# A change to a kernel

A Trainium2 kernel in Tile for eight cores. Each change is traced through the code before it is run; then its result is given, and at the end why.

## The inputs

From the reference program:

~~~python
D_MODEL = 2048
BATCH = 1
SEQ = 256
DEPTH = 1
SG_GROUPS = 8
SG_GROUP_DIM = 128
SG_WIDTH = SG_GROUPS * SG_GROUP_DIM
SG_CHUNK = 128
N_HEADS = 8
N_KV_HEADS = 2
HEAD_DIM = 128
Q_PER_KV = N_HEADS // N_KV_HEADS
Q_WIDTH = N_HEADS * HEAD_DIM
KV_WIDTH = N_KV_HEADS * HEAD_DIM
WINDOW = 128
BLOCK = 128
ROPE_THETA = 500000.0
ROT_DIM = HEAD_DIM // 4
N_BRANCHES = 2
D_FF = 5632
CONV_WIDTH = 3
EPS = 1e-6
MASK_VALUE = -1e30
IN_WIDTH = 2 * SG_WIDTH + Q_WIDTH + 2 * KV_WIDTH + N_BRANCHES * D_MODEL
kernel_name = "hybrid_sgmlp_swa_sink_convffn_block"
_drawn_inputs = setup_float32
def setup_float32(seed: int = 0) -> dict:
    key = jax.random.key(0)
    ks = jax.random.split(key, 20)
    f32 = jnp.float32
    def nrm(k, shape, scale):
        return jax.random.normal(k, shape, f32) * scale
    def gain(k, n):
        return 1.0 + 0.05 * jax.random.normal(k, (DEPTH, n), f32)
    return {
        "x": nrm(ks[0], (BATCH, SEQ, D_MODEL), 1.0),
        "norm_mix_pre": gain(ks[1], D_MODEL),
        "w_in": nrm(ks[2], (DEPTH, D_MODEL, IN_WIDTH), D_MODEL ** -0.5),
        "sg_ln_g": gain(ks[3], SG_WIDTH),
        "sg_ln_b": nrm(ks[4], (DEPTH, SG_WIDTH), 0.02),
        "sg_w": nrm(ks[5], (DEPTH, SG_GROUPS, SG_CHUNK, SG_CHUNK), SG_CHUNK ** -0.5),
        "sg_b": 1.0 + nrm(ks[6], (DEPTH, SG_GROUPS, SG_CHUNK), 0.05),
        "attn_sink": nrm(ks[7], (DEPTH, N_HEADS), 1.0),
        "w_branch_a": nrm(ks[8], (DEPTH, SG_WIDTH, D_MODEL), SG_WIDTH ** -0.5),
        "w_branch_b": nrm(ks[9], (DEPTH, Q_WIDTH, D_MODEL), Q_WIDTH ** -0.5),
        "w_out": nrm(ks[10], (DEPTH, D_MODEL, D_MODEL), D_MODEL ** -0.5),
        "norm_mix_post": gain(ks[11], D_MODEL),
        "norm_ffn_pre": gain(ks[12], D_MODEL),
        "w_up": nrm(ks[13], (DEPTH, D_MODEL, 2 * D_FF), D_MODEL ** -0.5),
        "conv_w": nrm(ks[14], (DEPTH, CONV_WIDTH, 2 * D_FF), CONV_WIDTH ** -0.5),
        "conv_b": nrm(ks[15], (DEPTH, 2 * D_FF), 0.01),
        "w_down": nrm(ks[16], (DEPTH, D_FF, D_MODEL), D_FF ** -0.5),
        "norm_ffn_post": gain(ks[17], D_MODEL),
    }
def setup_float32(seed=0):
    import zlib
    import numpy as np
    out = dict(_drawn_inputs(seed))
    spreads = {}
    factors = {'sg_ln_b': 5.192, 'attn_sink': 42.656, 'conv_b': 6.996}
    for name, (base, spread) in spreads.items():
        noise = np.random.default_rng([zlib.crc32(name.encode()), seed]).standard_normal(out[name].shape)
        drawn = base * np.exp(spread * noise) if base else spread * noise
        out[name] = __import__('jax').numpy.asarray(drawn.astype(out[name].dtype))
    for name, factor in factors.items():
        out[name] = (out[name] * factor).astype(out[name].dtype)
    return out
def setup_inputs():
    return {k: jnp.asarray(v).astype(jnp.bfloat16) for k, v in setup_float32(0).items()}
~~~

## The kernel

This version passes the check below.

~~~python
import numpy as np
import ml_dtypes
from concourse import mybir
import concourse.bass as bass
ALL = ("core_a", "core_b", "hbm")
BF = mybir.dt.bfloat16
F32 = mybir.dt.float32
AF = mybir.ActivationFunctionType
OP = mybir.AluOpType
AX = mybir.AxisListType
ET = mybir.EngineType
P = 128
D = 2048
KD = 16
FF = 5632
FC = 704
EPS = 1e-6
def input_shard_spec():
    return {
        "sg_ln_g": (None, ALL),
        "sg_ln_b": (None, ALL),
        "sg_w": (None, ALL, None, None),
        "sg_b": (None, ALL, None),
        "attn_sink": (None, ALL),
        "w_branch_a": (None, None, ALL),
        "w_branch_b": (None, None, ALL),
        "w_out": (None, None, ALL),
        "norm_mix_post": (None, ALL),
        "w_down": (None, None, ALL),
        "norm_ffn_post": (None, ALL),
    }
def _tables():
    pos = np.arange(256, dtype=np.float32)
    inv = np.float32(500000.0) ** (-np.arange(0, 32, 2, dtype=np.float32) / np.float32(32))
    ang = pos[:, None] * inv[None, :].astype(np.float32)
    cos, sin = np.cos(ang), np.sin(ang)
    c = np.concatenate([cos, cos], 1)
    s = np.concatenate([-sin, sin], 1)
    rope = np.stack([c, s], 1).reshape(2, 128, 64).transpose(1, 0, 2).astype(np.float32)
    i = np.arange(128)
    m0 = np.where(i[None, :] > i[:, None], -1e30, 0.0)
    m1 = np.where(i[None, :] < i[:, None], -1e30, 0.0)
    cb = np.concatenate([np.eye(128), m0, m1, np.ones((128, 1))], 1).astype(ml_dtypes.bfloat16)
    cf = np.concatenate([np.eye(128), np.ones((128, 128)), rope.reshape(128, 128), np.full((128, 2), -0.5)], 1)
    return np.ascontiguousarray(cb), np.ascontiguousarray(cf.astype(np.float32))
def kernel(tc, ins, outs):
    nc = tc.nc
    V, A, G, T, S = nc.vector, nc.scalar, nc.gpsimd, nc.tensor, nc.sync
    ds = bass.ds
    cb_np, cf_np = _tables()
    cb_d = nc.inline_tensor(cb_np, name="const_b")
    cf_d = nc.inline_tensor(cf_np, name="const_f")
    w_in, w_up = ins["w_in"], ins["w_up"]
    x_d = ins["x"][0]
    with (
        tc.sbuf_pool(name="sb", bufs=1) as sb,
        tc.psum_pool(name="ps", bufs=8) as psp,
        nc.allow_non_contiguous_dma(reason="column slices"),
    ):
        def st(shape, dt, name, tag=None):
            return sb.tile(shape, dt, name=name, tag=tag or name)
        def bank(shape, dt=F32, name="bank"):
            return psp.tile(shape, dt, name=name, tag="bank")
        xt = [st([P, 2, D], BF, "xt")][0]
        x_r = x_d.rearrange("(t p) d -> p t d", p=P)
        cb = st([P, 385], BF, "cb")
        cf = st([P, 386], F32, "cf")
        S.dma_start(out=cb[:], in_=cb_d[:, :])
        for c, eng in ((0, S), (1, A), (2, S), (3, A)):
            eng.dma_start(out=xt[:, :, c * 512:(c + 1) * 512], in_=x_r[:, :, c * 512:(c + 1) * 512])
        ident, mask0, mask1, ones1 = cb[:, 0:128], cb[:, 128:256], cb[:, 256:384], cb[:, 384:385]
        identf, onesf, rope, mhalf = cf[:, 0:128], cf[:, 128:256], cf[:, 256:384].rearrange("p (t c) -> p t c", t=2), cf[:, 384:386]
        va = st([32, P], BF, "va")
        G.dma_start(out=va[0:16, :], in_=ins["norm_mix_pre"][0].rearrange("(r c) -> r c", c=P))
        G.dma_start(out=va[16:32, :], in_=ins["norm_ffn_pre"][0].rearrange("(r c) -> r c", c=P))
        A.dma_start(out=cf[:], in_=cf_d[:, :])
        ps_ = S.partition_id()
        pg = G.partition_id()
        pv = V.partition_id()
        wtm = [st([P, 8, 320], BF, f"wtm{j}") for j in range(2)]
        wu = st([P, KD, P], BF, "wu")
        wg = [st([P, KD, 256], BF, f"wg{b}") for b in range(2)]
        win_r = w_in[0].rearrange("(k p) c -> p k c", p=P)
        for j in range(2):
            ks = slice(j * 8, j * 8 + 8)
            S.dma_start(out=wtm[j][:, :, 0:128], in_=win_r[:, ks, ds(ps_ * 128 + 1024, 128)])
            S.dma_start(out=wtm[j][:, :, 128:256], in_=win_r[:, ks, ds(ps_ * 128 + 2048, 128)])
            S.dma_start(out=wtm[j][:, :, 256:320], in_=win_r[:, ks, ds(ps_ * 64 + 3072, 64)])
        S.dma_start(out=wu[:], in_=win_r[:, :, ds(ps_ * 128, 128)])
        for b in range(2):
            S.dma_start(out=wg[b][:], in_=win_r[:, :, ds(ps_ * 256 + (3584 + 2048 * b), 256)])
        wbr = [st([P, 8, 256], BF, f"wbr{b}") for b in range(2)]
        S.dma_start(out=wbr[0][:], in_=ins["w_branch_a"][0].rearrange("(k p) c -> p k c", p=P))
        S.dma_start(out=wbr[1][:], in_=ins["w_branch_b"][0].rearrange("(k p) c -> p k c", p=P))
        wo = st([P, KD, 256], BF, "wo")
        S.dma_start(out=wo[:], in_=ins["w_out"][0].rearrange("(k p) c -> p k c", p=P))
        lng = st([P, 2, P], BF, "lng")
        G.dma_start(out=lng[:, 0, :], in_=ins["sg_ln_g"][0:1, :].partition_broadcast(P))
        G.dma_start(out=lng[:, 1, :], in_=ins["sg_ln_b"][0:1, :].partition_broadcast(P))
        sgw = st([P, P], BF, "sgw")
        G.dma_start(out=sgw[:], in_=ins["sg_w"][0, 0])
        sgb = st([1, P], BF, "sgb")
        G.dma_start(out=sgb[:], in_=ins["sg_b"][0])
        sinkb = st([P, 1], BF, "sinkb")
        G.dma_start(out=sinkb[:], in_=ins["attn_sink"][0:1, 0:1].partition_broadcast(P))
        g3b = st([P, 256], BF, "g3b")
        G.dma_start(out=g3b[:], in_=ins["norm_ffn_post"][0:1, :].partition_broadcast(P))
        vb = st([48, P], BF, "vb")
        G.dma_start(out=vb[0:2, :], in_=ins["norm_mix_post"][0].rearrange("(r c) -> r c", c=P))
        G.dma_start(out=vb[2:4, :], in_=ins["norm_ffn_pre"][0, ds(pg * 256, 256)].rearrange("(r c) -> r c", c=P))
        for gv_, off in ((0, 0), (1, FF)):
            for j in range(3):
                o = 4 + (gv_ * 4 + j) * 5
                G.dma_start(out=vb[o:o + 5, :], in_=ins["conv_w"][0, j, ds(pg * FC + off, 640)].rearrange("(r c) -> r c", c=P))
                G.dma_start(out=vb[44 + j:45 + j, gv_ * 64:gv_ * 64 + 64], in_=ins["conv_w"][0, j:j + 1, ds(pg * FC + (off + 640), 64)])
            o = 4 + (gv_ * 4 + 3) * 5
            G.dma_start(out=vb[o:o + 5, :], in_=ins["conv_b"][0, ds(pg * FC + off, 640)].rearrange("(r c) -> r c", c=P))
            G.dma_start(out=vb[47:48, gv_ * 64:gv_ * 64 + 64], in_=ins["conv_b"][0:1, ds(pg * FC + (off + 640), 64)])
        rc = st([P, 8, 2, 34], F32, "rc")
        aTa = st([P, 8, 256], BF, "aTa")
        bTa = [st([P, 8, P], BF, f"bTa{h}") for h in range(2)]
        ma = [st([P, 8, 2, P], BF, f"ma{h}") for h in range(2)]
        ya = [st([P, 8, 2, P], BF, f"ya{h}") for h in range(2)]
        sa = [st([P, 8, 4], F32, f"sa{h}") for h in range(2)]
        flat = "p r t c -> p r (t c)"
        acta = [st([P, 8, 256], BF, f"acta{i}") for i in range(3)]
        own = [t[:] for t in acta]
        acta = own + [ma[0][:].rearrange(flat), ma[1][:].rearrange(flat), aTa[:]]
        fsa = [st([P, 8, 1], F32, f"fsa{h}") for h in range(2)]
        oa = [ya[h][:].rearrange(flat) for h in range(2)]
        shared = [rc[:], aTa[:], *[t[:] for t in bTa + ma + ya + sa + fsa], *own]
        with tc.collective(replica_groups=[list(range(8))], shared_outs=shared, sems=28) as cc:
            sems = iter(cc.sems)
            def ag(dst, src, pat="R p f -> S p R f"):
                sem = next(sems)
                inc = cc.remote_dma_broadcast_einops(dst, src, remote_sem=sem, repeat=pat)
                cc.wait_inc(sem, inc, acquire=[dst])
            body(nc, tc, cc, ag, st, bank, locals(), ins, outs)
def body(nc, tc, cc, ag, st, bank, L, ins, outs):
    V, A, G, T, S = nc.vector, nc.scalar, nc.gpsimd, nc.tensor, nc.sync
    ds = bass.ds
    xt, cb, va, vb, wtm, wu, wg, wbr, wo = (L[k] for k in ("xt", "cb", "va", "vb", "wtm", "wu", "wg", "wbr", "wo"))
    ident, mask0, mask1, ones1, identf, onesf, rope, mhalf = (
        L[k] for k in ("ident", "mask0", "mask1", "ones1", "identf", "onesf", "rope", "mhalf"))
    lng, sgw, sgb, sinkb, g3b, pv = (L[k] for k in ("lng", "sgw", "sgb", "sinkb", "g3b", "pv"))
    rc, aTa, bTa, ma, ya, sa, acta, fsa, oa = (L[k] for k in ("rc", "aTa", "bTa", "ma", "ya", "sa", "acta", "fsa", "oa"))
    def rsq(out, in_):
        G.tensor_tensor(out, in_, mhalf[:, 0:in_.shape[1]], OP.pow)
    gps = bank([P, 32], BF)
    T.transpose(gps[:], va[:], ident[0:32, 0:32])
    gc = st([P, 32], F32, "gc")
    V.tensor_copy(gc[:], gps[:])
    g0c, g2c = gc[:, 0:16], gc[:, 16:32]
    hT = st([P, KD, 256], BF, "hT")
    xTr = st([P, KD, 256], BF, "xTr")
    for q in range(4):
        xp = bank([P, 4, 256], BF)
        for k in range(4):
            for t in range(2):
                kk = q * 4 + k
                T.transpose(xp[:, k, t * 128:(t + 1) * 128], xt[:, t, kk * 128:(kk + 1) * 128], ident)
        if q % 2 == 0:
            V.tensor_tensor(hT[:, q * 4:q * 4 + 4, :], xp[:], g0c[:, q * 4:q * 4 + 4].unsqueeze(2).to_broadcast([P, 4, 256]), OP.mult)
            A.copy(xTr[:, q * 4:q * 4 + 4, :], xp[:])
        else:
            for k in range(4):
                A.mul(hT[:, q * 4 + k, :], xp[:, k, :], g0c[:, q * 4 + k:q * 4 + k + 1])
            V.tensor_copy(xTr[:, q * 4:q * 4 + 4, :], xp[:])
    sx = st([P, 2], F32, "sx")
    jk = [st([P, 2, 2, 256], F32, "jka"), st([P, 2, 2, 256], F32, "jkb")]
    junk = st([P, 256], BF, "junk")
    A.activation(jk[0][:].bitcast(BF), xt[:, 0, :], AF.Square, accum_out=sx[:, 0:1])
    V.scalar_tensor_tensor(jk[1][:].bitcast(BF), xt[:, 1, :], 1.0, xt[:, 1, :], OP.mult, OP.mult, accum_out=sx[:, 1:2])
    mx = st([P, 2], F32, "mx")
    V.tensor_scalar(mx[:], sx[:], 1.0 / D, EPS, OP.mult, OP.add)
    rx = st([P, 2], F32, "rx")
    rsq(rx[:], mx[:])
    xo = st([P, 2, 256], BF, "xo")
    V.tensor_copy(xo[:], xt[:, :, ds(pv * 256, 256)])
    wup_r = ins['w_up'][0].rearrange("(k p) c -> p k c", p=P)
    wupg = [st([P, KD, 384], BF, "wupg0"), st([P, KD, 256], BF, "wupg1", "xt")]
    wupv = [st([P, KD, 384], BF, "wupv0"), st([P, KD, 256], BF, "wupv1")]
    wmix = st([P, KD, P], BF, "wmix")
    S.dma_start(out=wupg[0][:], in_=wup_r[:, :, ds(L['ps_'] * FC, 384)])
    S.dma_start(out=wupv[0][:], in_=wup_r[:, :, ds(L['ps_'] * FC + FF, 384)])
    S.dma_start(out=wupg[1][:], in_=wup_r[:, :, ds(L['ps_'] * FC + 384, 256)])
    S.dma_start(out=wupv[1][:], in_=wup_r[:, :, ds(L['ps_'] * FC + (FF + 384), 256)])
    S.dma_start(out=wmix[:, :, 0:64], in_=wup_r[:, :, ds(L['ps_'] * FC + 640, 64)])
    S.dma_start(out=wmix[:, :, 64:128], in_=wup_r[:, :, ds(L['ps_'] * FC + (FF + 640), 64)])
    tm = [bank([P, 320]) for _ in range(2)]
    for k in range(KD):
        for t in range(2):
            T.matmul(tm[t][:], hT[:, k, t * 128:(t + 1) * 128], wtm[k // 8][:, k % 8, :], start=(k == 0), stop=(k == KD - 1))
    gv = st([P, 2, P], F32, "gv")
    kvs = st([P, 2, 34], F32, "kvs")
    kvb = kvs[:].bitcast(BF)
    qs = st([P, 2, P], F32, "qs")
    for t in range(2):
        A.activation(gv[:, t, :], tm[t][:, 0:128], AF.Gelu_apprx_tanh, scale=rx[:, t:t + 1], accum_out=kvs[:, t, 32:33])
        A.activation(junk[:, 0:128], gv[:, t, :], AF.Square, accum_out=kvs[:, t, 33:34])
        V.tensor_scalar(kvb[:, t, 0:64], tm[t][:, 256:320], rx[:, t:t + 1], None, OP.mult)
    ag(rc[:], kvs[:], "R p t f -> S p R t f")
    for t in range(2):
        V.tensor_scalar(qs[:, t, :], tm[t][:, 128:256], rx[:, t:t + 1], None, OP.mult)
    def rowbc(dst_ps, r_col, name):
        dg = st([P, P], F32, name)
        V.tensor_scalar(dg[:], identf, r_col, None, OP.mult)
        T.matmul(dst_ps, onesf, dg[:], start=True, stop=True)
    rbp = bank([P, 2, P])
    for t in range(2):
        rowbc(rbp[:, t, :], rx[:, t:t + 1], f"dgx{t}")
    rbc = st([P, 256], F32, "rbc")
    V.tensor_copy(rbc[:], rbp[:].rearrange("p t c -> p (t c)"))
    def rope_apply(src, dst, name):
        t1 = st([P, 2, 32], F32, name + "1")
        t2 = st([P, 2, 32], F32, name + "2")
        V.tensor_tensor(t1[:], src[:, :, 0:32], rope[:, :, 0:32], OP.mult)
        V.tensor_tensor(t2[:, :, 0:16], src[:, :, 16:32], rope[:, :, 32:48], OP.mult)
        V.tensor_tensor(t2[:, :, 16:32], src[:, :, 0:16], rope[:, :, 48:64], OP.mult)
        V.tensor_tensor(dst[:, :, 0:32], t1[:], t2[:], OP.add)
        V.tensor_copy(dst[:, :, 32:128], src[:, :, 32:128])
    def tr2(src, name):
        pt = bank([P, 2, P], BF)
        for t in range(2):
            T.transpose(pt[:, t, :], src[:, t, :], ident)
        o = st([P, 256], BF, name)
        V.tensor_copy(o[:], pt[:].rearrange("p t c -> p (t c)"))
        return o
    pu = bank([P, 256])
    for k in range(KD):
        T.matmul(pu[:], L["wu"][:, k, :], hT[:, k, :], start=(k == 0), stop=(k == KD - 1))
    zu = st([P, 256], F32, "zu")
    V.tensor_tensor(zu[:], pu[:], rbc[:], OP.mult)
    uT = st([P, 256], BF, "uT")
    A.activation(uT[:], zu[:], AF.Gelu_apprx_tanh)
    qb = st([P, 2, P], BF, "qb")
    rope_apply(qs, qb, "rq")
    qT = tr2(qb, "qT")
    wTp = bank([P, P], BF)
    T.transpose(wTp[:], sgw[:], ident)
    wT = st([P, P], BF, "wT")
    V.tensor_copy(wT[:], wTp[:])
    sinkf = st([P, 2], F32, "sinkf")
    V.tensor_copy(sinkf[:, 0:1], sinkb[:])
    V.tensor_scalar(sinkf[:, 1:2], sinkb[:], -1.0, None, OP.mult)
    rcb = rc[:].bitcast(BF)
    ln = st([P, 2, 2], F32, "ln")
    V.tensor_reduce(ln[:], rc[:, :, :, 32:34].rearrange("p r t s -> p t s r"), AX.X, OP.add)
    V.tensor_scalar(ln[:], ln[:], 1.0 / 1024, None, OP.mult)
    mu2 = st([P, 2], F32, "mu2")
    V.tensor_tensor(mu2[:], ln[:, :, 0], ln[:, :, 0], OP.mult)
    var = st([P, 2], F32, "var")
    V.scalar_tensor_tensor(var[:], ln[:, :, 1], EPS, mu2[:], OP.add, OP.subtract)
    rl = st([P, 2], F32, "rl")
    rsq(rl[:], var[:])
    kq = st([P, 2, P], BF, "kq")
    hb = (pv // 4) * 2
    hv = hb + 4
    kr = st([P, 2, 2, 64], BF, "kr")
    V.tensor_copy(kr[:].rearrange("p t r c -> p r t c"), rcb[:, ds(hb, 2), :, 0:64])
    rope_apply(kr[:].rearrange("p t r c -> p t (r c)"), kq, "rk")
    kT = tr2(kq, "kT")
    vv = st([P, 2, 2, 64], BF, "vv")
    V.tensor_copy(vv[:].rearrange("p t r c -> p r t c"), rcb[:, ds(hv, 2), :, 0:64])
    SC = float(128 ** -0.5)
    bT = [st([P, P], BF, f"bT{h}") for h in range(2)]
    for h in range(2):
        sp = bank([P, 256])
        T.matmul(sp[:], qT[:, h * 128:(h + 1) * 128], kT[:], start=True, stop=False)
        T.matmul(sp[:, (1 - h) * 128:(2 - h) * 128], ident, mask0 if h == 0 else mask1, start=False, stop=True)
        rm = st([P, 1], F32, f"rm{h}")
        V.reduce_max(rm[:], sp[:], AX.X)
        nm = st([P, 1], F32, f"nm{h}")
        V.tensor_scalar(nm[:], rm[:], -SC, sinkf[:, 1:2], OP.mult, OP.min)
        pr = st([P, 256], BF, f"pr{h}")
        dn = st([P, 2], F32, f"dn{h}")
        A.activation(pr[:], sp[:], AF.Exp, bias=nm[:], scale=SC, accum_out=dn[:, 0:1])
        A.activation(dn[:, 1:2], sinkf[:, 0:1], AF.Exp, bias=nm[:])
        rd = st([P, 1], F32, f"rd{h}")
        V.tensor_tensor(rd[:], dn[:, 0:1], dn[:, 1:2], OP.add)
        V.reciprocal(rd[:], rd[:])
        V.tensor_scalar(pr[:], pr[:], rd[:], None, OP.mult)
        pT = bank([P, 2, P], BF)
        for kt in range(2):
            T.transpose(pT[:, kt, :], pr[:, kt * 128:(kt + 1) * 128], ident)
        pTs = st([P, 2, P], BF, f"pTs{h}")
        V.tensor_copy(pTs[:], pT[:])
        bp = bank([P, P])
        for kt in range(2):
            T.matmul(bp[:], vv[:, kt].rearrange("p r c -> p (r c)"), pTs[:, kt, :], start=(kt == 0), stop=(kt == 1))
        A.copy(bT[h][:], bp[:])
        ag(bTa[h][:], bT[h][:])
    aT = st([P, 256], BF, "aT")
    vz = bank([P, 2, P])
    onr = st([1, P], BF, "onr")
    V.memset(onr[:], 1.0)
    for t in range(2):
        vn = st([P, P], BF, f"vn{t}")
        V.tensor_scalar(vn[:], gv[:, t, :], ln[:, t, 0:1], rl[:, t:t + 1], OP.subtract, OP.mult)
        V.tensor_tensor(vn[:], vn[:], lng[:, 0, :], OP.mult)
        V.tensor_tensor(vn[:], vn[:], lng[:, 1, :], OP.add)
        T.matmul(vz[:, t, :], vn[:], wT[:], start=True, stop=False)
        T.matmul(vz[:, t, :], onr[:], sgb[:], start=False, stop=True)
    V.tensor_tensor(aT[:], vz[:].rearrange("p t c -> p (t c)"), uT[:], OP.mult)
    ag(aTa[:], aT[:])
    th = []
    zgt = st([P, 2, 2, 256], F32, "zgt", "jkb")
    gbt = st([P, 4, 2, P], F32, "gbt", "jka")
    for b in range(2):
        pg_ = bank([P, 2, 256])
        for dt in range(2):
            for k in range(KD):
                T.matmul(pg_[:, dt, :], wg[b][:, k, dt * 128:(dt + 1) * 128], hT[:, k, :], start=(k == 0), stop=(k == KD - 1))
        zg = zgt[:, b]
        V.tensor_tensor(zg[:], pg_[:], rbc[:].unsqueeze(1).to_broadcast([P, 2, 256]), OP.mult)
        th_ = st([P, 2, 256], BF, f"th{b}")
        A.activation(th_[:], zg[:], AF.Tanh, scale=0.5)
        th.append(th_)
    wdt = [st([P, 3, 5, 256], BF, "wd0", "wg0"), st([P, 3, 5, 256], BF, "wd1", "wg1"), st([P, 2, 5, 256], BF, "wd2", "wtm0")]
    wdh = st([P, 8, 256], BF, "wdh", "wu")
    for r in range(8):
        S.dma_start(out=wdt[r // 3][:, r % 3], in_=ins["w_down"][0, r * FC:r * FC + 640, :].rearrange("(i p) c -> p i c", p=P))
    S.dma_start(out=wdh[64:128], in_=ins["w_down"][0].rearrange("(r q) c -> q r c", q=FC)[640:704])
    vps = bank([P, 48], BF)
    T.transpose(vps[:], vb[:], ident[0:48, 0:48])
    vc = st([P, 48], F32, "vc")
    V.tensor_copy(vc[:], vps[:])
    g1o, g2o = vc[:, 0:2], vc[:, 2:4]
    g12 = st([P, 2], F32, "g12")
    V.tensor_tensor(g12[:], g1o, g2o, OP.mult)
    xg1 = st([P, 2, 256], BF, "xg1")
    V.tensor_tensor(xg1[:], xTr[:, ds(pv * 2, 2), :], g1o.unsqueeze(2).to_broadcast([P, 2, 256]), OP.mult)
    xg2 = xTr
    for k in range(KD):
        V.tensor_scalar(xg2[:, k, :], xTr[:, k, :], g2c[:, k:k + 1], None, OP.mult)
    for h in range(2):
        hs = slice(h * 128, (h + 1) * 128)
        pb = []
        for b in range(2):
            p_ = bank([P, 2, P])
            for dt in range(2):
                for r in range(8):
                    rhs = aTa[:, r, hs] if b == 0 else bTa[h][:, r, :]
                    T.matmul(p_[:, dt, :], wbr[b][:, r, dt * 128:(dt + 1) * 128], rhs, start=(r == 0), stop=(r == 7))
            s_ = gbt[:, 2 * h + b]
            V.scalar_tensor_tensor(s_[:], th[b][:, :, hs], 1.0, p_[:], OP.add, OP.mult)
            pb.append(s_)
        m = st([P, 2, P], BF, f"m{h}")
        V.tensor_tensor(m[:], pb[0][:], pb[1][:], OP.add)
        ag(ma[h][:], m[:], "R p t f -> S p R t f")
    yg1 = []
    for h in range(2):
        hs = slice(h * 128, (h + 1) * 128)
        yp = bank([P, 2, P])
        for dt in range(2):
            for k in range(KD):
                T.matmul(yp[:, dt, :], wo[:, k, dt * 128:(dt + 1) * 128], ma[h][:, k // 2, k % 2, :], start=(k == 0), stop=(k == KD - 1))
        y2 = st([P, 2, P], BF, f"y2{h}")
        for dt in range(2):
            V.tensor_scalar(y2[:, dt, :], yp[:, dt, :], g12[:, dt:dt + 1], None, OP.mult)
        ag(ya[h][:], y2[:], "R p t f -> S p R t f")
        q1 = st([P, 2, P], BF, f"q1{h}")
        A.activation(q1[:], yp[:], AF.Square)
        q2 = st([P, 2, P], BF, f"q2{h}")
        V.tensor_tensor(q2[:], yp[:], xg1[:, :, hs], OP.mult)
        q3 = st([P, 2, P], BF, f"q3{h}")
        y1 = st([P, 2, P], BF, f"y1{h}")
        for dt in range(2):
            A.activation(q3[:, dt, :], yp[:, dt, :], AF.Square, scale=g1o[:, dt:dt + 1])
        for dt in range(2):
            A.mul(y1[:, dt, :], yp[:, dt, :], g1o[:, dt:dt + 1])
        yg1.append(y1)
        spq = bank([P, 4])
        for i, q in enumerate((q1, q2, q3)):
            for dt in range(2):
                T.matmul(spq[:, i:i + 1], q[:, dt, :], ones1, start=(dt == 0), stop=(dt == 1))
        ss = st([P, 4], F32, f"ss{h}")
        V.memset(ss[:, 3:4], 0.0)
        V.tensor_copy(ss[:, 0:3], spq[:, 0:3])
        ag(sa[h][:], ss[:])
    up = [st([P, 2, 258], BF, f"up{i}") for i in range(5)] + [st([P, 1, 258], BF, "up5")]
    for i in range(6):
        G.memset(up[i][:, :, 0:1], 0.0)
        G.memset(up[i][:, :, 257:258], 0.0)
    mvt = st([P, 2, KD, P], BF, "mvt", "hT")
    mv = [mvt[:, 0], mvt[:, 1]]
    r1s = []
    def wrow(gv_, j, i):
        if i == 5:
            return vc[:, 44 + j:45 + j]
        o = 4 + (gv_ * 4 + j) * 5 + i
        return vc[:, o:o + 1]
    for h in range(2):
        hs = slice(h * 128, (h + 1) * 128)
        sr = st([P, 4], F32, f"sr{h}")
        V.tensor_reduce(sr[:], sa[h][:].rearrange("p r s -> p s r"), AX.X, OP.add)
        m1 = st([P, 1], F32, f"m1{h}")
        V.tensor_scalar(m1[:], sr[:, 0:1], 1.0 / D, 4 * EPS, OP.mult, OP.add)
        r1 = st([P, 1], F32, f"r1{h}")
        rsq(r1[:], m1[:])
        r1s.append(r1)
        rp1 = bank([P, P])
        rowbc(rp1[:], r1[:], f"dg1{h}")
        r1b = st([P, P], BF, f"r1b{h}")
        V.tensor_copy(r1b[:], rp1[:])
        yv = ya[h][:].rearrange("p r t c -> p (r t) c")
        for c in range(4):
            cs = slice(c * 4, c * 4 + 4)
            V.tensor_tensor(mv[h][:, cs, :], yv[:, cs, :], r1b[:].unsqueeze(1).to_broadcast([P, 4, P]), OP.mult)
            V.tensor_tensor(mv[h][:, cs, :], mv[h][:, cs, :], xg2[:, cs, hs], OP.add)
        e1 = st([P, 1], F32, f"e1{h}")
        V.tensor_scalar(e1[:], sr[:, 2:3], r1[:], None, OP.mult)
        V.scalar_tensor_tensor(e1[:], sr[:, 1:2], 2.0, e1[:], OP.mult, OP.add)
        V.scalar_tensor_tensor(e1[:], e1[:], r1[:], sx[:, h:h + 1], OP.mult, OP.add)
        V.tensor_scalar(e1[:], e1[:], 1.0 / D, EPS, OP.mult, OP.add)
        r2 = st([P, 1], F32, f"r2{h}")
        rsq(r2[:], e1[:])
        rp2 = bank([P, P])
        rowbc(rp2[:], r2[:], f"dg2{h}")
        r2b = st([P, P], F32, f"r2b{h}")
        V.tensor_copy(r2b[:], rp2[:])
        lo, n = (0, 127) if h == 0 else (127, 129)
        for i in range(6):
            nt = 2 if i < 5 else 1
            pu_ = bank([P, 2, P])
            for gv_ in range(nt):
                for k in range(KD):
                    if i == 5:
                        w = wmix[:, k, :]
                    else:
                        w = (wupg, wupv)[gv_][i // 3][:, k, (i % 3) * 128:(i % 3) * 128 + 128]
                    T.matmul(pu_[:, gv_, :], w, mv[h][:, k, :], start=(k == 0), stop=(k == KD - 1))
            V.tensor_tensor(up[i][:, :, 1 + h * 128:129 + h * 128], pu_[:, 0:nt, :], r2b[:].unsqueeze(1).to_broadcast([P, nt, P]), OP.mult)
            cv = []
            for gv_ in range(nt):
                u_ = up[i][:, gv_, :]
                c0 = st([P, 129], BF, f"c{h}{i}{gv_}", f"c{i}{gv_}")
                o = 47 if i == 5 else 4 + (gv_ * 4 + 3) * 5 + i
                A.activation(c0[:, 0:n], u_[:, lo + 1:lo + 1 + n], AF.Identity, bias=vc[:, o:o + 1], scale=wrow(gv_, 1, i))
                V.scalar_tensor_tensor(c0[:, 0:n], u_[:, lo:lo + n], wrow(gv_, 0, i), c0[:, 0:n], OP.mult, OP.add)
                V.scalar_tensor_tensor(c0[:, 0:n], u_[:, lo + 2:lo + 2 + n], wrow(gv_, 2, i), c0[:, 0:n], OP.mult, OP.add)
                cv.append(c0)
            gl = st([P, 129], BF, f"gl{h}{i}", f"gl{i}")
            ac = st([P, 129], BF, f"ac{h}{i}")
            if i < 5:
                A.activation(gl[:, 0:n], cv[0][:, 0:n], AF.Gelu_apprx_tanh)
                V.tensor_tensor(ac[:, 0:n], gl[:, 0:n], cv[1][:, 0:n], OP.mult)
            else:
                A.activation(gl[64:128, 0:n], cv[0][0:64, 0:n], AF.Gelu_apprx_tanh)
                V.tensor_tensor(ac[64:128, 0:n], gl[64:128, 0:n], cv[0][64:128, 0:n], OP.mult)
            q = slice(0, 128) if i < 5 else slice(64, 128)
            ag(acta[i][q, :, lo:lo + n], ac[q, 0:n])
    for h in range(2):
        hs = slice(h * 128, (h + 1) * 128)
        fp = bank([P, 256])
        first = True
        for i in range(5):
            for r in range(8):
                T.matmul(fp[:], acta[i][:, r, hs], wdt[r // 3][:, r % 3, i, :], start=first, stop=False)
                first = False
        for r in range(8):
            T.matmul(fp[:], acta[5][64:128, r, hs], wdh[64:128, r, :], start=False, stop=(r == 7))
        fs = st([P, 1], F32, f"fs{h}")
        A.activation(junk[:, 0:256], fp[:], AF.Square, accum_out=fs[:])
        ag(fsa[h][:], fs[:])
        fg = st([P, 256], F32, f"fg{h}")
        V.tensor_tensor(fg[:], fp[:], g3b[:], OP.mult)
        xp2 = bank([P, 2, P], BF)
        for dt in range(2):
            T.transpose(xp2[:, dt, :], yg1[h][:, dt, :], ident)
        x2 = st([P, 256], F32, f"x2{h}")
        V.scalar_tensor_tensor(x2[:], xp2[:].rearrange("p t c -> p (t c)"), r1s[h][:], xo[:, h, :], OP.mult, OP.add)
        f1 = st([P, 1], F32, f"f1{h}")
        V.tensor_reduce(f1[:], fsa[h][:].rearrange("p r s -> p s r"), AX.X, OP.add)
        V.tensor_scalar(f1[:], f1[:], 1.0 / D, EPS, OP.mult, OP.add)
        r3 = st([P, 1], F32, f"r3{h}")
        rsq(r3[:], f1[:])
        ob = st([P, 256], BF, f"ob{h}")
        V.scalar_tensor_tensor(ob[:], fg[:], r3[:], x2[:], OP.mult, OP.add)
        ag(oa[h], ob[:])
        S.dma_start(out=outs[0][0, hs, :], in_=oa[h].rearrange("p r c -> p (r c)"))
~~~

## The check

Each version is built for the chip and then run in the instruction-level simulator with its race detector on. The run must end, and the outputs must be finite and agree with the reference within bounds. A version can fail by a data race, a semaphore race, a deadlock, NaN or inf, wrong values, a read of memory that it has not written, or a refusal by the build. The simulator fills memory that was never written with NaN and refuses most reads of bytes that still belong to an earlier tile. Tile gives a tile its slot at its first write; tiles of one tag take their slots in the order in which the code first writes them, while other ready work may be reordered; a deadlock over slots is found when the kernel is built.

## Change 1, to the kernel above

~~~diff
--- before.py
+++ after.py
@@ -77,45 +77,51 @@
         ps_ = S.partition_id()
         pg = G.partition_id()
         pv = V.partition_id()
-        wtm = [st([P, 8, 320], BF, f"wtm{j}") for j in range(2)]
+        lng = st([P, 2, P], BF, "lng")
+        sgw = st([P, P], BF, "sgw")
+        sgb = st([1, P], BF, "sgb")
+        sinkb = st([P, 1], BF, "sinkb")
+        g3b = st([P, 256], BF, "g3b")
+        G.dma_start(out=sgw[:], in_=ins["sg_w"][0, 0])
+        G.dma_start(out=lng[:, 0, :], in_=ins["sg_ln_g"][0:1, :].partition_broadcast(P))
+        G.dma_start(out=lng[:, 1, :], in_=ins["sg_ln_b"][0:1, :].partition_broadcast(P))
+        A.dma_start(out=sgb[:], in_=ins["sg_b"][0])
+        A.dma_start(out=sinkb[:], in_=ins["attn_sink"][0:1, 0:1].partition_broadcast(P))
+        wtm = [st([P, 4, 320], BF, f"wtm{j}") for j in range(4)]
         wu = st([P, KD, P], BF, "wu")
         wg = [st([P, KD, 256], BF, f"wg{b}") for b in range(2)]
         win_r = w_in[0].rearrange("(k p) c -> p k c", p=P)
-        for j in range(2):
-            ks = slice(j * 8, j * 8 + 8)
+        for j in range(4):
+            ks = slice(j * 4, j * 4 + 4)
             S.dma_start(out=wtm[j][:, :, 0:128], in_=win_r[:, ks, ds(ps_ * 128 + 1024, 128)])
             S.dma_start(out=wtm[j][:, :, 128:256], in_=win_r[:, ks, ds(ps_ * 128 + 2048, 128)])
             S.dma_start(out=wtm[j][:, :, 256:320], in_=win_r[:, ks, ds(ps_ * 64 + 3072, 64)])
-        S.dma_start(out=wu[:], in_=win_r[:, :, ds(ps_ * 128, 128)])
+        for j in range(4):
+            ks = slice(j * 4, j * 4 + 4)
+            S.dma_start(out=wu[:, ks, :], in_=win_r[:, ks, ds(ps_ * 128, 128)])
         for b in range(2):
-            S.dma_start(out=wg[b][:], in_=win_r[:, :, ds(ps_ * 256 + (3584 + 2048 * b), 256)])
+            for j in range(4):
+                ks = slice(j * 4, j * 4 + 4)
+                S.dma_start(out=wg[b][:, ks, :], in_=win_r[:, ks, ds(ps_ * 256 + (3584 + 2048 * b), 256)])
         wbr = [st([P, 8, 256], BF, f"wbr{b}") for b in range(2)]
-        S.dma_start(out=wbr[0][:], in_=ins["w_branch_a"][0].rearrange("(k p) c -> p k c", p=P))
-        S.dma_start(out=wbr[1][:], in_=ins["w_branch_b"][0].rearrange("(k p) c -> p k c", p=P))
+        for b, n in enumerate(("w_branch_a", "w_branch_b")):
+            for j in range(2):
+                ks = slice(j * 4, j * 4 + 4)
+                S.dma_start(out=wbr[b][:, ks, :], in_=ins[n][0].rearrange("(k p) c -> p k c", p=P)[:, ks, :])
+        vb = st([8, P], BF, "vb")
+        S.dma_start(out=vb[0:2, :], in_=ins["norm_mix_post"][0].rearrange("(r c) -> r c", c=P))
+        S.dma_start(out=vb[2:4, :], in_=ins["norm_ffn_pre"][0, ds(ps_ * 256, 256)].rearrange("(r c) -> r c", c=P))
+        vx = st([5, 2, 4, P], BF, "vx")
+        for gv_, off in ((0, 0), (1, FF)):
+            S.dma_start(out=vx[:, gv_, 0:3, :], in_=ins["conv_w"][0, :, ds(ps_ * FC + off, 640)].rearrange("j (r c) -> r j c", c=P))
+            S.dma_start(out=vx[:, gv_, 3, :], in_=ins["conv_b"][0, ds(ps_ * FC + off, 640)].rearrange("(r c) -> r c", c=P))
+            S.dma_start(out=vb[4:7, gv_ * 64:gv_ * 64 + 64], in_=ins["conv_w"][0, :, ds(ps_ * FC + (off + 640), 64)])
+            S.dma_start(out=vb[7:8, gv_ * 64:gv_ * 64 + 64], in_=ins["conv_b"][0:1, ds(ps_ * FC + (off + 640), 64)])
+        S.dma_start(out=g3b[:], in_=ins["norm_ffn_post"][0:1, :].partition_broadcast(P))
         wo = st([P, KD, 256], BF, "wo")
-        S.dma_start(out=wo[:], in_=ins["w_out"][0].rearrange("(k p) c -> p k c", p=P))
-        lng = st([P, 2, P], BF, "lng")
-        G.dma_start(out=lng[:, 0, :], in_=ins["sg_ln_g"][0:1, :].partition_broadcast(P))
-        G.dma_start(out=lng[:, 1, :], in_=ins["sg_ln_b"][0:1, :].partition_broadcast(P))
-        sgw = st([P, P], BF, "sgw")
-        G.dma_start(out=sgw[:], in_=ins["sg_w"][0, 0])
-        sgb = st([1, P], BF, "sgb")
-        G.dma_start(out=sgb[:], in_=ins["sg_b"][0])
-        sinkb = st([P, 1], BF, "sinkb")
-        G.dma_start(out=sinkb[:], in_=ins["attn_sink"][0:1, 0:1].partition_broadcast(P))
-        g3b = st([P, 256], BF, "g3b")
-        G.dma_start(out=g3b[:], in_=ins["norm_ffn_post"][0:1, :].partition_broadcast(P))
-        vb = st([48, P], BF, "vb")
-        G.dma_start(out=vb[0:2, :], in_=ins["norm_mix_post"][0].rearrange("(r c) -> r c", c=P))
-        G.dma_start(out=vb[2:4, :], in_=ins["norm_ffn_pre"][0, ds(pg * 256, 256)].rearrange("(r c) -> r c", c=P))
-        for gv_, off in ((0, 0), (1, FF)):
-            for j in range(3):
-                o = 4 + (gv_ * 4 + j) * 5
-                G.dma_start(out=vb[o:o + 5, :], in_=ins["conv_w"][0, j, ds(pg * FC + off, 640)].rearrange("(r c) -> r c", c=P))
-                G.dma_start(out=vb[44 + j:45 + j, gv_ * 64:gv_ * 64 + 64], in_=ins["conv_w"][0, j:j + 1, ds(pg * FC + (off + 640), 64)])
-            o = 4 + (gv_ * 4 + 3) * 5
-            G.dma_start(out=vb[o:o + 5, :], in_=ins["conv_b"][0, ds(pg * FC + off, 640)].rearrange("(r c) -> r c", c=P))
-            G.dma_start(out=vb[47:48, gv_ * 64:gv_ * 64 + 64], in_=ins["conv_b"][0:1, ds(pg * FC + (off + 640), 64)])
+        for j in range(4):
+            ks = slice(j * 4, j * 4 + 4)
+            S.dma_start(out=wo[:, ks, :], in_=ins["w_out"][0].rearrange("(k p) c -> p k c", p=P)[:, ks, :])
         rc = st([P, 8, 2, 34], F32, "rc")
         aTa = st([P, 8, 256], BF, "aTa")
         bTa = [st([P, 8, P], BF, f"bTa{h}") for h in range(2)]
@@ -178,19 +184,22 @@
     xo = st([P, 2, 256], BF, "xo")
     V.tensor_copy(xo[:], xt[:, :, ds(pv * 256, 256)])
     wup_r = ins['w_up'][0].rearrange("(k p) c -> p k c", p=P)
-    wupg = [st([P, KD, 384], BF, "wupg0"), st([P, KD, 256], BF, "wupg1", "xt")]
-    wupv = [st([P, KD, 384], BF, "wupv0"), st([P, KD, 256], BF, "wupv1")]
-    wmix = st([P, KD, P], BF, "wmix")
-    S.dma_start(out=wupg[0][:], in_=wup_r[:, :, ds(L['ps_'] * FC, 384)])
-    S.dma_start(out=wupv[0][:], in_=wup_r[:, :, ds(L['ps_'] * FC + FF, 384)])
-    S.dma_start(out=wupg[1][:], in_=wup_r[:, :, ds(L['ps_'] * FC + 384, 256)])
-    S.dma_start(out=wupv[1][:], in_=wup_r[:, :, ds(L['ps_'] * FC + (FF + 384), 256)])
-    S.dma_start(out=wmix[:, :, 0:64], in_=wup_r[:, :, ds(L['ps_'] * FC + 640, 64)])
-    S.dma_start(out=wmix[:, :, 64:128], in_=wup_r[:, :, ds(L['ps_'] * FC + (FF + 640), 64)])
+    wup0 = st([P, KD, 2, 384], BF, "wup0")
+    wup1 = [st([P, 6, 2, 320], BF, "wup1a", "xt"), st([P, 10, 2, 320], BF, "wup1b")]
+    def wup1s(k, g_, c):
+        return wup1[0][:, k, g_, c] if k < 6 else wup1[1][:, k - 6, g_, c]
+    for j in range(4):
+        ks = slice(j * 4, j * 4 + 4)
+        for g_ in range(2):
+            S.dma_start(out=wup0[:, ks, g_, :], in_=wup_r[:, ks, ds(L['ps_'] * FC + g_ * FF, 384)])
+    for k0, n in ((0, 3), (3, 3), (6, 3), (9, 3), (12, 4)):
+        for g_ in range(2):
+            t_, o_ = (wup1[0], k0) if k0 < 6 else (wup1[1], k0 - 6)
+            S.dma_start(out=t_[:, o_:o_ + n, g_, :], in_=wup_r[:, k0:k0 + n, ds(L['ps_'] * FC + (384 + g_ * FF), 320)])
     tm = [bank([P, 320]) for _ in range(2)]
     for k in range(KD):
         for t in range(2):
-            T.matmul(tm[t][:], hT[:, k, t * 128:(t + 1) * 128], wtm[k // 8][:, k % 8, :], start=(k == 0), stop=(k == KD - 1))
+            T.matmul(tm[t][:], hT[:, k, t * 128:(t + 1) * 128], wtm[k // 4][:, k % 4, :], start=(k == 0), stop=(k == KD - 1))
     gv = st([P, 2, P], F32, "gv")
     kvs = st([P, 2, 34], F32, "kvs")
     kvb = kvs[:].bitcast(BF)
@@ -316,15 +325,21 @@
         th_ = st([P, 2, 256], BF, f"th{b}")
         A.activation(th_[:], zg[:], AF.Tanh, scale=0.5)
         th.append(th_)
-    wdt = [st([P, 3, 5, 256], BF, "wd0", "wg0"), st([P, 3, 5, 256], BF, "wd1", "wg1"), st([P, 2, 5, 256], BF, "wd2", "wtm0")]
+    wdt = [st([P, 3, 5, 256], BF, "wd0", "wg0"), st([P, 3, 5, 256], BF, "wd1", "wg1"), st([P, 1, 5, 256], BF, "wd2", "wtm0"), st([P, 1, 5, 256], BF, "wd3", "wtm1")]
     wdh = st([P, 8, 256], BF, "wdh", "wu")
+    wds = [wdt[0][:, 0], wdt[0][:, 1], wdt[0][:, 2], wdt[1][:, 0], wdt[1][:, 1], wdt[1][:, 2], wdt[2][:, 0], wdt[3][:, 0]]
     for r in range(8):
-        S.dma_start(out=wdt[r // 3][:, r % 3], in_=ins["w_down"][0, r * FC:r * FC + 640, :].rearrange("(i p) c -> p i c", p=P))
+        S.dma_start(out=wds[r], in_=ins["w_down"][0, r * FC:r * FC + 640, :].rearrange("(i p) c -> p i c", p=P))
     S.dma_start(out=wdh[64:128], in_=ins["w_down"][0].rearrange("(r q) c -> q r c", q=FC)[640:704])
-    vps = bank([P, 48], BF)
-    T.transpose(vps[:], vb[:], ident[0:48, 0:48])
-    vc = st([P, 48], F32, "vc")
-    V.tensor_copy(vc[:], vps[:])
+    vx = L["vx"]
+    vps = bank([P, 56], BF)
+    T.transpose(vps[:, 0:8], vb[:], ident[0:8, 0:8])
+    for i in range(8):
+        T.transpose(vps[:, 8 + i * 6:13 + i * 6], vx[:, i // 4, i % 4, :], ident[0:5, 0:5])
+    vc = st([P, 56], F32, "vc")
+    V.memset(vc[:], 0.0)
+    V.tensor_copy(vc[:, 0:8], vps[:, 0:8])
+    V.tensor_copy(vc[:, 8:56].rearrange("p (a b) -> p a b", b=6)[:, :, 0:5], vps[:, 8:56].rearrange("p (a b) -> p a b", b=6)[:, :, 0:5])
     g1o, g2o = vc[:, 0:2], vc[:, 2:4]
     g12 = st([P, 2], F32, "g12")
     V.tensor_tensor(g12[:], g1o, g2o, OP.mult)
@@ -387,8 +402,8 @@
     r1s = []
     def wrow(gv_, j, i):
         if i == 5:
-            return vc[:, 44 + j:45 + j]
-        o = 4 + (gv_ * 4 + j) * 5 + i
+            return vc[:, 4 + j:5 + j]
+        o = 8 + (gv_ * 4 + j) * 6 + i
         return vc[:, o:o + 1]
     for h in range(2):
         hs = slice(h * 128, (h + 1) * 128)
@@ -421,21 +436,28 @@
         V.tensor_copy(r2b[:], rp2[:])
         lo, n = (0, 127) if h == 0 else (127, 129)
         for i in range(6):
+            if h == 0 and i == 5:
+                wmix = st([P, KD, P], BF, "wmix", "wbr0")
+                for g_ in range(2):
+                    V.tensor_copy(wmix[:, 0:6, g_ * 64:g_ * 64 + 64], wup1[0][:, :, g_, 256:320])
+                    V.tensor_copy(wmix[:, 6:16, g_ * 64:g_ * 64 + 64], wup1[1][:, :, g_, 256:320])
             nt = 2 if i < 5 else 1
             pu_ = bank([P, 2, P])
             for gv_ in range(nt):
                 for k in range(KD):
                     if i == 5:
                         w = wmix[:, k, :]
+                    elif i < 3:
+                        w = wup0[:, k, gv_, i * 128:i * 128 + 128]
                     else:
-                        w = (wupg, wupv)[gv_][i // 3][:, k, (i % 3) * 128:(i % 3) * 128 + 128]
+                        w = wup1s(k, gv_, slice((i - 3) * 128, (i - 2) * 128))
                     T.matmul(pu_[:, gv_, :], w, mv[h][:, k, :], start=(k == 0), stop=(k == KD - 1))
             V.tensor_tensor(up[i][:, :, 1 + h * 128:129 + h * 128], pu_[:, 0:nt, :], r2b[:].unsqueeze(1).to_broadcast([P, nt, P]), OP.mult)
             cv = []
             for gv_ in range(nt):
                 u_ = up[i][:, gv_, :]
                 c0 = st([P, 129], BF, f"c{h}{i}{gv_}", f"c{i}{gv_}")
-                o = 47 if i == 5 else 4 + (gv_ * 4 + 3) * 5 + i
+                o = 7 if i == 5 else 8 + (gv_ * 4 + 3) * 6 + i
                 A.activation(c0[:, 0:n], u_[:, lo + 1:lo + 1 + n], AF.Identity, bias=vc[:, o:o + 1], scale=wrow(gv_, 1, i))
                 V.scalar_tensor_tensor(c0[:, 0:n], u_[:, lo:lo + n], wrow(gv_, 0, i), c0[:, 0:n], OP.mult, OP.add)
                 V.scalar_tensor_tensor(c0[:, 0:n], u_[:, lo + 2:lo + 2 + n], wrow(gv_, 2, i), c0[:, 0:n], OP.mult, OP.add)
@@ -456,7 +478,7 @@
         first = True
         for i in range(5):
             for r in range(8):
-                T.matmul(fp[:], acta[i][:, r, hs], wdt[r // 3][:, r % 3, i, :], start=first, stop=False)
+                T.matmul(fp[:], acta[i][:, r, hs], wds[r][:, i, :], start=first, stop=False)
                 first = False
         for r in range(8):
             T.matmul(fp[:], acta[5][64:128, r, hs], wdh[64:128, r, :], start=False, stop=(r == 7))
~~~

### Trace

1. Hunks in order.
 - Hunk 1 moves `lng`, `sgw`, `sgb`, `sinkb`, `g3b` up and spreads their loads over G, A and S. It splits `wtm` from two tiles `[P, 8, 320]` to four `[P, 4, 320]`, and cuts the `wu`, `wg`, `wbr` and `wo` loads by k. It replaces `vb` `[48, P]` with `vb` `[8, P]` plus `vx` `[5, 2, 4, P]`.
 - Hunk 2 replaces `wupg`, `wupv` and `wmix` with `wup0` `[P, 16, 2, 384]`, `wup1a` `[P, 6, 2, 320]` on tag "xt" and `wup1b` `[P, 10, 2, 320]`. The `tm` matmuls index `wtm[k // 4][:, k % 4, :]`.
 - Hunk 3 splits `wd2` over tags "wtm0" and "wtm1", adds the list `wds`, and builds `vc` `[P, 56]` from nine transposes in one bank.
 - Hunk 4 gives `wrow` new columns.
 - Hunk 5 builds `wmix` on tag "wbr0" with four V copies at h=0, i=5, and takes `w` from the new tiles; the bias column moves.
 - Hunk 6 reads `wds[r][:, i, :]`.

2. Are the cut loads complete? With j = 0, 1, 2, 3, `ks` is 0:4, 4:8, 8:12, 12:16, so `wu`, `wg` and `wo` get all 16 k rows. `wbr` with j = 0, 1 covers 0:8. For `wtm`, each j writes columns 0:128, 128:256 and 256:320 of its own tile. The matmul at k=0 reads `wtm[0][:, 0]`, at k=7 `wtm[1][:, 3]`, at k=15 `wtm[3][:, 3]`; the DMA put global k = 4j + (k % 4) in each. All agree.

3. `vb`: rows 0:2 and 2:4 each take 256 values as 2 × 128. Rows 4:7 take columns 0:64 for gv_=0 and 64:128 for gv_=1, shape `[3, 64]` on both sides, and row 7 likewise from `conv_b`. All 8 × 128 elements are written before the transpose, so no NaN enters it. The register is now `ps_`, on S, where the DMA is issued; `pg` is merely unused.

4. `vx`: the source `[3, 640]` rearranged "j (r c) -> r j c" is `[5, 3, 128]`, matching `vx[:, gv_, 0:3, :]`; slot 3 gets the bias as `[5, 128]`. Both gv_ are written, so every byte is covered. The partition axis is dim 0 only on the SBUF side, as the Trainium skill's SBUF page demands.

5. The `vc` transposes write five bf16 columns. Does the odd count spoil a neighbour? The Trainium skill's PSUM page says a 2-byte transpose writes whole 4-byte words, and an odd count zeroes the half-word after the last element. Transpose i starts at column 8+6i: 8, 14, 20, ..., 50. Every start is even, so each pair is an aligned word. For i=0 the columns are 8..12 and the padding is 13; for i=7 they are 50..54 and the padding is 55, inside the 56 columns. No neighbour is hit. Each transpose clears the bank's bits, but none accumulates, so the data of the earlier ones stays.

6. Are the padding columns read? The copy out takes `[:, :, 0:5]` of each group of six, and `vps[:, 0:8]` is wholly written. `V.memset(vc[:], 0.0)` fills the rest of `vc`; it and the copies overlap in the same tile and Tile orders them. `vc[:, 8:56]` is 48 columns, 8 × 6, so the view is sound. Each copy has one PSUM input and an fp32 SBUF output, which VectorE may do. The operand `vx[:, i // 4, i % 4, :]` is `[5, 128]` at partition 0 with `ident[0:5, 0:5]`: legal.

7. The column map. `wrow(gv_, j, i)` gives 8 + (gv_*4+j)*6 + i; transpose index i' = gv_*4+j holds `vx[:, gv_, j]`, column r being chunk r. For gv_=1, j=2, i=4 this is 48, from transpose 6 (44..48): right. The bias uses j=3: gv_=1, i=0 gives 50, transpose 7. For i=5, columns 4, 5, 6 are the taps and 7 the bias, gate on partitions 0:64 and value on 64:128, as `wmix` has it. `g1o` and `g2o` remain columns 0:2 and 2:4.

8. Up-projection weights. `wup0` holds columns 0:384 of each half; i=2 reads 256:384. `wup1` holds 384:704: i=3 reads 0:128 (384..511), i=4 reads 128:256, and the tail 256:320 is 640..703. The k chunks (0,3), (3,3) fill `wup1[0]` rows 0:6; (6,3), (9,3), (12,4) land at 0, 3 and 6 of `wup1[1]`, ending at 10. k=5 reads `wup1[0][:, 5]`, k=6 `wup1[1][:, 0]`, k=15 `wup1[1][:, 9]`. The four `wmix` copies cover k 0:6 and 6:16 for both halves, so `wmix` is full before i=5 reads it, and it still lives at h=1.

9. Slot reuse. "xt": 7680 bytes in 8192; the readers of `xt` (transposes, the two squares, the `xo` copy) stand earlier, and none waits on a later S load. "wtm0" and "wtm1": 2560 in 2560, released by the `tm` matmuls. "wbr0": `wmix` is 4096 in 4096; the last reader of `wbr[0]` is the branch matmul at h=1, before the loop that writes `wmix`, and that matmul needs nothing from `wmix`. No cycle over slots forms. "wd0" and "wd1" are unchanged in size.

10. Space. Growth is `vx` 2048, `wup0` plus `wup1b` 37376 against 36864, and `vc` +32: 2592 bytes. The tiles made in `kernel` come to 101068 bytes per partition, with `wg` 16384, `acta` 12288, `wtm` 10240 and `xt`, `wbr`, `ma`, `ya`, `wo` 8192 each among them. Those of `body` come to 109254, with `wup0` 24576, `wup1b` 12800, `hT`, `xTr` and the `jk` pair 8192 each, `up` 5676, the y/q tiles 5120, and `c`, `gl`, `ac` 7482. The sum is 210322. Rounding each tile to 32 bytes adds about 1998, giving 212320, against about 212,800. It fits with about 500 bytes, a thin margin; any hidden constant of the builder is not in the printed lines.

11. Down weights and queues. `wds[0..7]` lists tiles 0, 0, 0, 1, 1, 1, 2, 3, so r=0, 5, 6, 7 hit `wdt[0][:, 0]`, `wdt[1][:, 2]`, `wdt[2][:, 0]`, `wdt[3][:, 0]`. The DMA writes and the matmuls read through the same list. The moved A and S loads are plain copies with no cast, allowed on those queues. `L["vx"]` is set before `locals()` is taken. The `ag` sequence is untouched, so the 28 semaphores and the shared buffers are as before.

12. Weighing. No index, coverage or slot fault was found. The riskiest new access is the five-column transpose into a shared bank, closed by the stride `8 + i * 6` and the copy of `0:5`. The residual risk is the SBUF total, about 500 bytes under the limit. The forecast is a pass, with a space refusal the likeliest alternative.

Verdict before the run: it passes the check (chance of passing: 86 in 100).

### Result

The version passed the check.

## Why change 1 passed

A near version read memory that it had not written, or went out of bounds:

~~~text
concourse.bass_interp.WorkerFailure: Worker process crashed during simulation: 1 (exit code 1), 2 (exit code 1), 3 (exit code 1), 4 (exit code 1), 5 (exit code 1), 6 (exit code 1), 7 (exit code 1), 8 (exit code 1)
Worker 1 raised ValueError: vb_165: access pattern [[640, 3], [1, 640]] at element offset 512, with 2-byte elements, spans bytes [0, 1280) of each partition, counted from the tensor's first byte there, but the tensor's bytes there are [0, 256). On trn2 a run past the end does not wrap into the next partition: it lands on whatever is allocated after the tensor in the same one. Keep the access inside the tensor, or allocate one tensor that covers the whole range
[cut]
~~~

From that version to this one:

~~~diff
--- before.py
+++ after.py
@@ -109,13 +109,13 @@
                 ks = slice(j * 4, j * 4 + 4)
                 S.dma_start(out=wbr[b][:, ks, :], in_=ins[n][0].rearrange("(k p) c -> p k c", p=P)[:, ks, :])
-        vb = st([48, P], BF, "vb")
+        vb = st([8, P], BF, "vb")
         S.dma_start(out=vb[0:2, :], in_=ins["norm_mix_post"][0].rearrange("(r c) -> r c", c=P))
         S.dma_start(out=vb[2:4, :], in_=ins["norm_ffn_pre"][0, ds(ps_ * 256, 256)].rearrange("(r c) -> r c", c=P))
+        vx = st([5, 2, 4, P], BF, "vx")
         for gv_, off in ((0, 0), (1, FF)):
-            o = 4 + gv_ * 20
-            S.dma_start(out=vb[o:o + 15, :].rearrange("(j r) c -> j r c", j=3), in_=ins["conv_w"][0, :, ds(ps_ * FC + off, 640)].rearrange("j (r c) -> j r c", c=P))
-            S.dma_start(out=vb[44:47, gv_ * 64:gv_ * 64 + 64], in_=ins["conv_w"][0, :, ds(ps_ * FC + (off + 640), 64)])
-            S.dma_start(out=vb[o + 15:o + 20, :], in_=ins["conv_b"][0, ds(ps_ * FC + off, 640)].rearrange("(r c) -> r c", c=P))
-            S.dma_start(out=vb[47:48, gv_ * 64:gv_ * 64 + 64], in_=ins["conv_b"][0:1, ds(ps_ * FC + (off + 640), 64)])
+            S.dma_start(out=vx[:, gv_, 0:3, :], in_=ins["conv_w"][0, :, ds(ps_ * FC + off, 640)].rearrange("j (r c) -> r j c", c=P))
+            S.dma_start(out=vx[:, gv_, 3, :], in_=ins["conv_b"][0, ds(ps_ * FC + off, 640)].rearrange("(r c) -> r c", c=P))
+            S.dma_start(out=vb[4:7, gv_ * 64:gv_ * 64 + 64], in_=ins["conv_w"][0, :, ds(ps_ * FC + (off + 640), 64)])
+            S.dma_start(out=vb[7:8, gv_ * 64:gv_ * 64 + 64], in_=ins["conv_b"][0:1, ds(ps_ * FC + (off + 640), 64)])
         S.dma_start(out=g3b[:], in_=ins["norm_ffn_post"][0:1, :].partition_broadcast(P))
         wo = st([P, KD, 256], BF, "wo")
@@ -332,8 +332,13 @@
         S.dma_start(out=wds[r], in_=ins["w_down"][0, r * FC:r * FC + 640, :].rearrange("(i p) c -> p i c", p=P))
     S.dma_start(out=wdh[64:128], in_=ins["w_down"][0].rearrange("(r q) c -> q r c", q=FC)[640:704])
-    vps = bank([P, 48], BF)
-    T.transpose(vps[:], vb[:], ident[0:48, 0:48])
-    vc = st([P, 48], F32, "vc")
-    V.tensor_copy(vc[:], vps[:])
+    vx = L["vx"]
+    vps = bank([P, 56], BF)
+    T.transpose(vps[:, 0:8], vb[:], ident[0:8, 0:8])
+    for i in range(8):
+        T.transpose(vps[:, 8 + i * 6:13 + i * 6], vx[:, i // 4, i % 4, :], ident[0:5, 0:5])
+    vc = st([P, 56], F32, "vc")
+    V.memset(vc[:], 0.0)
+    V.tensor_copy(vc[:, 0:8], vps[:, 0:8])
+    V.tensor_copy(vc[:, 8:56].rearrange("p (a b) -> p a b", b=6)[:, :, 0:5], vps[:, 8:56].rearrange("p (a b) -> p a b", b=6)[:, :, 0:5])
     g1o, g2o = vc[:, 0:2], vc[:, 2:4]
     g12 = st([P, 2], F32, "g12")
@@ -398,6 +403,6 @@
     def wrow(gv_, j, i):
         if i == 5:
-            return vc[:, 44 + j:45 + j]
-        o = 4 + (gv_ * 4 + j) * 5 + i
+            return vc[:, 4 + j:5 + j]
+        o = 8 + (gv_ * 4 + j) * 6 + i
         return vc[:, o:o + 1]
     for h in range(2):
@@ -453,5 +458,5 @@
                 u_ = up[i][:, gv_, :]
                 c0 = st([P, 129], BF, f"c{h}{i}{gv_}", f"c{i}{gv_}")
-                o = 47 if i == 5 else 4 + (gv_ * 4 + 3) * 5 + i
+                o = 7 if i == 5 else 8 + (gv_ * 4 + 3) * 6 + i
                 A.activation(c0[:, 0:n], u_[:, lo + 1:lo + 1 + n], AF.Identity, bias=vc[:, o:o + 1], scale=wrow(gv_, 1, i))
                 V.scalar_tensor_tensor(c0[:, 0:n], u_[:, lo:lo + n], wrow(gv_, 0, i), c0[:, 0:n], OP.mult, OP.add)
~~~

The likeliest break was loading the conv weights, chunk by chunk, with one DMA per half. The near version viewed `vb[o:o + 15, :]` as `"(j r) c -> j r c"`, so the later dimension r stepped whole rows. At o = 4 the offset is 4 × 128 = 512, the first dimension steps 5 × 128 = 640, and r and c merge into a run of 640 elements. The message names that pattern: 1280 bytes in a partition where `vb` has 256.

The message says that a run past the end of a row does not wrap into the next partition; the rule behind it, in the Trainium skill's SBUF and DMA pages, is that partitions come from dim 0 alone. Here `vx[:, gv_, 0:3, :]` keeps r on five partitions and puts j in the free dimension; the reordering `"j (r c) -> r j c"` is on the DRAM side.

The new layout needs eight transposes of five bf16 columns. The skill's PSUM page has a transpose write 4-byte words, zeroing the half-word after an odd count. Starts `8 + i * 6` are even, so pairs are aligned and the zero falls in the sixth column, which the `[:, :, 0:5]` copy skips. `wrow` and the bias column use the same stride: gv_=1, j=2, i=4 gives 48, the last of 44..48.

The trace in hindsight. Step 4 decided the case: it matched the `[5, 3, 128]` source to `vx` and named dim 0 as the partition axis, the point on which the near version fell. Steps 5 to 7 closed what that layout brings in, with odd transposes, padding and column map. Step 10's sums recount to 101068 + 109254 = 210322, and with 1998 of rounding 212320, which leaves about 500 bytes under about 212,800; it rested on the builder having no further hidden constant, and the pass settles that the version fits. The near version's message bears out step 4's rule; that version on a chip is not run.

To carry over. When small DMAs are merged into one, check that the SBUF side steps partitions only in dim 0 and put any regrouping on the DRAM side. If the new layout brings odd-width 2-byte transposes into one PSUM bank, check that each starts on a 4-byte boundary and leaves a spare column.
